# A change to a kernel

A Trainium2 kernel in raw Bass. Each change is traced through the code before it is run; then its result is given, and at the end why.

## The inputs

From the reference program:

~~~python
D_MODEL = 2048
BATCH = 1
SEQ = 256
DEPTH = 1
FOX_HEADS = 8
FOX_HEAD_DIM = 128
FOX_WIDTH = FOX_HEADS * FOX_HEAD_DIM
SWA_Q_HEADS = 16
SWA_KV_HEADS = 2
SWA_HEAD_DIM = 64
SWA_WIDTH = SWA_Q_HEADS * SWA_HEAD_DIM
SWA_KV_WIDTH = SWA_KV_HEADS * SWA_HEAD_DIM
WINDOW = 128
Q_BLOCK = 128
ROPE_THETA = 10000.0
PLE_DIM = 256
NORM_EPS = 1e-6
SPLIT_SIZES = (
    FOX_WIDTH,
    FOX_WIDTH,
    FOX_WIDTH,
    FOX_WIDTH,
    FOX_HEADS,
    SWA_WIDTH,
    SWA_KV_WIDTH,
    SWA_KV_WIDTH,
    SWA_WIDTH,
    D_MODEL,
    D_MODEL,
)
N_IN = sum(SPLIT_SIZES)
kernel_name = "fox_swa_sink_gated_hybrid"
_drawn_inputs = setup_inputs
def setup_inputs(seed: int = 0) -> dict:
    key = jax.random.key(seed)
    ks = jax.random.split(key, 16)
    f32 = jnp.float32
    x = jax.random.normal(ks[0], (BATCH, SEQ, D_MODEL), f32)
    p = jax.random.normal(ks[1], (DEPTH, BATCH, SEQ, PLE_DIM), f32)
    offset = jax.random.randint(ks[2], (BATCH, 1), 0, 1024, dtype=jnp.int32)
    positions = (offset + jnp.arange(SEQ, dtype=jnp.int32)[None, :]).astype(jnp.int32)
    pre_norm_g = 1.0 + 0.05 * jax.random.normal(ks[3], (DEPTH, D_MODEL), f32)
    w_in = jax.random.normal(ks[4], (DEPTH, D_MODEL, N_IN), f32) * D_MODEL ** -0.5
    b_forget = jax.random.uniform(ks[5], (DEPTH, FOX_HEADS), f32, 1.0, 4.0)
    sinks = 0.5 * jax.random.normal(ks[6], (DEPTH, SWA_Q_HEADS), f32)
    w_o_fox = jax.random.normal(ks[7], (DEPTH, FOX_WIDTH, D_MODEL), f32) * FOX_WIDTH ** -0.5
    w_o_swa = jax.random.normal(ks[8], (DEPTH, SWA_WIDTH, D_MODEL), f32) * SWA_WIDTH ** -0.5
    w_out = jax.random.normal(ks[9], (DEPTH, D_MODEL, D_MODEL), f32) * D_MODEL ** -0.5
    post_norm_g = 1.0 + 0.05 * jax.random.normal(ks[10], (DEPTH, D_MODEL), f32)
    w_ple = jax.random.normal(ks[11], (DEPTH, PLE_DIM, D_MODEL), f32) * PLE_DIM ** -0.5
    w_ple_gate = jax.random.normal(ks[12], (DEPTH, D_MODEL, D_MODEL), f32) * D_MODEL ** -0.5
    return {"x": x, "p": p, "positions": positions, "pre_norm_g": pre_norm_g, "w_in": w_in,
            "b_forget": b_forget, "sinks": sinks, "w_o_fox": w_o_fox, "w_o_swa": w_o_swa,
            "w_out": w_out, "post_norm_g": post_norm_g, "w_ple": w_ple, "w_ple_gate": w_ple_gate}
def setup_inputs(seed=0):
    import zlib
    import numpy as np
    out = dict(_drawn_inputs(seed))
    spreads = {}
    factors = {'sinks': 6.554}
    for name, (base, spread) in spreads.items():
        noise = np.random.default_rng([zlib.crc32(name.encode()), seed]).standard_normal(out[name].shape)
        drawn = base * np.exp(spread * noise) if base else spread * noise
        out[name] = __import__('jax').numpy.asarray(drawn.astype(out[name].dtype))
    for name, factor in factors.items():
        out[name] = (out[name] * factor).astype(out[name].dtype)
    return out
~~~

## The kernel

This version passes the check below. Parts that the changes do not touch are left out, as marked.

~~~python
from contextlib import ExitStack
import numpy as np
import concourse.bass as bass
from concourse import mybir
F32 = mybir.dt.float32
F32R = mybir.dt.float32r
I32 = mybir.dt.int32
ACT = mybir.ActivationFunctionType
ALU = mybir.AluOpType
AX = mybir.AxisListType
P = 128
D_MODEL, SEQ = 2048, 256
FOX_HEADS, FOX_DIM = 8, 128
FOX_WIDTH = FOX_HEADS * FOX_DIM
SWA_HEADS, SWA_KV, SWA_DIM = 16, 2, 64
SWA_WIDTH = SWA_HEADS * SWA_DIM
KV_WIDTH = SWA_KV * SWA_DIM
GROUP = SWA_HEADS // SWA_KV
PLE_DIM = 256
EPS = 1e-6
ROPE_THETA = 10000.0
HALF = SWA_DIM // 2
MASKED = -1e30
NT = SEQ // P
KT = D_MODEL // P
N = 512
UK = 2
RING = 4
NC = D_MODEL // N
UPC = KT // UK
UPO = FOX_WIDTH // P // UK
_SIZES = (FOX_WIDTH,) * 4 + (FOX_HEADS, SWA_WIDTH, KV_WIDTH, KV_WIDTH, SWA_WIDTH, D_MODEL, D_MODEL)
C_QA, C_KA, C_VA, C_ZA, C_F, C_QB, C_KB, C_VB, C_ZB, C_GA, C_GB = np.cumsum((0,) + _SIZES[:-1]).tolist()
KVF = 2 * KV_WIDTH + FOX_HEADS
CHUNKS = [("kvf", 0, C_KB), ("qb", 0, C_QB), ("qb", 1, C_QB + N), ("zb", 0, C_ZB), ("zb", 1, C_ZB + N)]
# ... lines 36 to 38 left out
NCH = len(CHUNKS)
U_MIX = NCH * UPC
MIX_UNITS = 2 * UPC + 2 * UPO
E0, E1 = 1, NC - 1
U_E0 = U_MIX + NC * MIX_UNITS
U_OUT = U_E0 + E0
U_E1 = U_OUT + NC * UPC
U_GATE = U_E1 + E1
U_END = U_GATE + NC * UPC
G_MIX = NCH
G_E0 = G_MIX + 4 * NC
G_OUT = G_E0 + E0
G_E1 = G_OUT + NC
G_GATE = G_E1 + E1
HEADS = SWA_HEADS + FOX_HEADS
SCORES_AT = [5 * UPC + 2 * h for h in range(SWA_HEADS)] + [72, 76, 80, 84, 101, 103, 105, 107]
HEAD_AT = {u: h for h, u in enumerate(SCORES_AT)}
DECAY_AT = 14
BIAS_AT = 22
T_USES = [(12, "kbT", 0), (20, "qbT", 0), (21, "qbT", 1), (28, "qbT", 2), (29, "qbT", 3), (31, "pT", 0),
# ... lines 59 to 64 left out
T_INDEX = {use[1:]: i for i, use in enumerate(T_USES)}
T_AT = {}
for _u in T_USES:
    T_AT.setdefault(_u[0], []).append(_u[1:])
T_MIX = len(T_USES)
T_XN = T_MIX + 2 * NC
# ... lines 71 to 73 left out
ROUND = 12582912.0
PI_BELOW = 3.1415925
def build(nc, x, p, positions, pre_norm_g, w_in, b_forget, sinks, w_o_fox, w_o_swa, w_out, post_norm_g,
          w_ple, w_ple_gate, inv_freq, out):
    ctx = ExitStack()
    def sb(name, shape, dt=F32, stack=ctx):
        return stack.enter_context(nc.sbuf_tensor(name, shape, dt))
    def sem(name):
        return ctx.enter_context(nc.semaphore(name))
    with ctx:
# ... lines 84 to 91 left out
        g1T = sb("g1T", [P, KT])
        sumsq = sb("sumsq", [P, NT])
        rms = sb("rms", [P, 5, NT])
        sumsq2 = sb("sumsq2", [P, NC, NT])
        rms2 = sb("rms2", [P, 3, NT])
        with ExitStack() as early:
            x_in = sb("x_in", [P, NT, D_MODEL], stack=early)
# ... lines 99 to 101 left out
            x_new = sb("x_new", [P, NT, D_MODEL], stack=late)
# ... lines 103 to 133 left out
        sg = sb("sg", [P, 2, NT, N])
# ... lines 135 to 137 left out
        g2_sb = sb("g2_sb", [P, D_MODEL])
        decay_rows = probsT[0:FOX_HEADS, 0, :]
        acc = [ctx.enter_context(nc.psum_tensor(f"acc{i}", [P, NT, N], F32)) for i in range(2)]
        tp = [ctx.enter_context(nc.psum_tensor(f"tp{i}", [P, N], F32)) for i in range(2)]
        sc = ctx.enter_context(nc.psum_tensor("sc", [P, N], F32))
        ov = ctx.enter_context(nc.psum_tensor("ov", [P, N], F32))
        four = [tp[0], tp[1], sc, ov]
        w_loaded = [sem(f"w_loaded{i}") for i in range(RING)]
        hi_ready, lo_ready, unit_done = sem("hi_ready"), sem("lo_ready"), sem("unit_done")
        acc_out = [sem("acc_out0"), sem("acc_out1")]
        t_done = sem("t_done")
        t_out = [sem("t_out0"), sem("t_out1")]
        x_loaded = [sem(f"x_loaded{i}") for i in range(4)]
        g1_loaded, pos_loaded, small_loaded, p_loaded = sem("g1_loaded"), sem("pos_loaded"), sem("small_loaded"), sem("p_loaded")
        late_loaded = [sem("x_res_loaded"), sem("g2_loaded")]
        ident_ready, masks_ready, const_ready = sem("ident_ready"), sem("masks_ready"), sem("const_ready")
# ... lines 154 to 166 left out
        merged_ready = sem("merged_ready")
        sq_ready = sem("sq_ready")
# ... lines 169 to 171 left out
        decay_dram = nc.dram_tensor("decay_dram", (FOX_HEADS, 3 * P), F32, kind="Internal").ap()
        x_v = x.rearrange("b (t p) d -> p (b t) d", p=P)
# ... lines 174 to 180 left out
        def width(u):
            return KVF if isinstance(u, int) and u < UPC else N
        def loaded(slot, turn_):
            if isinstance(turn_, int) and turn_ < UPC // RING:
                return 32 * (turn_ + 1)
            return turn_ * 16 + 16 + 16 * (UPC // RING)
        def t_bank(i):
            return tp[i % 2]
        def left(eng, g):
            eng.wait_ge(acc_out[g % 2], g // 2 + 1)
        def t_left(eng, i):
            eng.wait_ge(t_out[i % 2], i // 2 + 1)
        block = ctx.enter_context(nc.Block())
        @block.sync
        def _(sp):
            def load(u, slot, view, k, cols):
                count = sp.lower_val(u - RING + 1)
                dma = sp.dma_start(w_st[:, slot, :, :], view[:, k:k + UK, cols])
                dma.wait_op(lo_ready, count, "sem-ge")
                dma.then_inc(w_loaded[slot], 16)
            for t in range(NT):
                sp.dma_start(x_in[:, t, 0:N], x_v[:, t, 0:N]).then_inc(x_loaded[0], 16)
            for u in range(UPC):
                if u >= RING:
                    sp.wait_ge(lo_ready, u - RING + 1)
                s, k = u % RING, UK * u
                sp.dma_start(w_st[:, s, :, 0:2 * KV_WIDTH],
                             w_in_v[:, k:k + UK, C_KB:C_KB + 2 * KV_WIDTH]).then_inc(w_loaded[s], 16)
                sp.dma_start(w_st[:, s, :, 2 * KV_WIDTH:KVF],
                             w_in_v[:, k:k + UK, C_F:C_F + FOX_HEADS]).then_inc(w_loaded[s], 16)
                if u < 3:
                    for t in range(NT):
                        cols = slice((u + 1) * N, (u + 2) * N)
                        sp.dma_start(x_in[:, t, cols], x_v[:, t, cols]).then_inc(x_loaded[u + 1], 16)
            for c in range(1, NCH):
                for j in range(UPC):
                    load(c * UPC + j, j % RING, w_in_v, UK * j, slice(CHUNKS[c][2], CHUNKS[c][2] + N))
            with sp.Fori(0, NC) as i:
                u = i * MIX_UNITS + U_MIX
                for j in range(UPC):
                    load(u + j, j % RING, w_in_v, UK * j, bass.ds(i * N + C_GA, N))
                for j in range(UPC):
                    load(u + (UPC + j), j % RING, w_in_v, UK * j, bass.ds(i * N + C_GB, N))
                for j in range(UPO):
                    load(u + (2 * UPC + j), j % RING, swa_v, UK * j, bass.ds(i * N, N))
                for j in range(UPO):
                    load(u + (2 * UPC + UPO + j), j % RING, fox_v, UK * j, bass.ds(i * N, N))
            for n in range(E0):
                load(U_E0 + n, (U_E0 + n) % RING, ple_w, 0, slice(n * N, (n + 1) * N))
            with sp.Fori(0, NC) as i:
                u = i * UPC + U_OUT
                for j in range(UPC):
                    load(u + j, (U_OUT + j) % RING, out_w, UK * j, bass.ds(i * N, N))
                    if j == UPC - 2:
                        sp.dma_start(x_res[:, :, bass.ds(i * N, N)], x_v[:, :, bass.ds(i * N, N)]).then_inc(late_loaded[0], 16)
                        sp.dma_start(g2_sb[:, bass.ds(i * N, N)],
                                     post_norm_g[0, bass.ds(i * N, N)].partition_broadcast(P)).then_inc(late_loaded[1], 16)
            for n in range(E1):
                load(U_E1 + n, (U_E1 + n) % RING, ple_w, 0, slice((E0 + n) * N, (E0 + n + 1) * N))
            with sp.Fori(0, NC) as i:
                u = i * UPC + U_GATE
                for j in range(UPC):
                    load(u + j, j % RING, gate_w, UK * j, bass.ds(i * N, N))
            sp.wait_ge(result_ready, NC)
            sp.dma_start(out_v[:, :, (NC - 1) * N:], sg[:, (NC - 1) % 2, :, :]).then_inc(stored[(NC - 1) % 2], 16)
            for s in stored:
                sp.wait_ge(s, 16 * NC // 2)
        @block.gpsimd
        def _(pool):
# ... lines 250 to 274 left out
            for c in range(3):
# ... lines 276 to 299 left out
                if c:
                    pool.tensor_tensor(rot[:, :, :], rtmp[:, :, :], rot[:, :, :], ALU.add).then_inc(rope_done, 1)
                else:
                    for kv in range(SWA_KV):
# ... lines 304 to 310 left out
            pool.tensor_tensor(rms2[:, 2, :], rms2[:, 0, :], rms2[:, 1, :], ALU.pow).then_inc(pow2_ready, 1)
        @block.scalar
        def _(act):
            act.dma_start(pos_i[:, :], positions).then_inc(pos_loaded, 16)
            act.dma_start(inv_sb[:, :], inv_freq.partition_broadcast(P)).then_inc(pos_loaded, 16)
            act.dma_start(g1T[:, :], pre_norm_g).then_inc(g1_loaded, 16)
            act.dma_start(bf_sb[:, :], b_forget[0].partition_broadcast(P)).then_inc(small_loaded, 16)
            act.dma_start(sink_sb[:, :], sinks[0].partition_broadcast(P)).then_inc(small_loaded, 16)
            act.dma_start(p_in[:, :, :], p.rearrange("a b (t p) d -> p (a b t) d", p=P)).then_inc(p_loaded, 16)
            act.wait_ge(angle_ready, 1)
            act.activation(trig[:, 0:2, :, :], ang[:, :, :, :], ACT.Sin).then_inc(trig_ready, 1)
            def w_high(u, slot, turn_):
                act.wait_ge(w_loaded[slot], loaded(slot, turn_))
                if not isinstance(u, int) or u >= RING:
                    act.wait_ge(unit_done, u - RING + 1)
                w = width(u)
                act.activation(w_hi[:, slot, :, 0:w], w_st[:, slot, :, 0:w], ACT.Copy).then_inc(hi_ready, 1)
            def x_high(j):
                act.wait_ge(xT_done, j + 1)
                for k in range(2):
                    r_ = act.activation(hT_hi[:, 2 * j + k, :], four[j % 4][:, k * SEQ:(k + 1) * SEQ], ACT.Copy,
                                        scale=g1T[:, 2 * j + k:2 * j + k + 1])
                r_.then_inc(hT_hi_ready, 1)
            def evacuate(c):
                what, g, _ = CHUNKS[c]
                a = acc[c % 2]
                act.wait_ge(unit_done, UPC * (c + 1))
                if what == "kvf":
                    act.wait_ge(r_ready, 1)
# ... lines 340 to 366 left out
            def exps(h):
                act.wait_ge(neg_max, h + 1)
                b = probs[:, h % 2, :]
                for t, cols in ((0, slice(0, P)), (1, slice(P, 3 * P))):
                    r_ = act.activation(b[:, cols], b[:, cols], ACT.Exp, bias=row[:, 1, h, t:t + 1],
                                        accum_out=row[:, 2, h, t:t + 1])
                if h < SWA_HEADS:
                    r_ = act.activation(row[:, 3, h, :], row[:, 1, h, :], ACT.Exp, bias=sink_sb[:, h:h + 1])
                r_.then_inc(exp_done, 1)
# ... lines 376 to 390 left out
                    act.activation(dst[:, 2 * n:2 * n + 2, :], src[:, :].rearrange("p (k s) -> p k s", s=SEQ),
                                   ACT.Copy, scale=scale).then_inc(t_out[i % 2], 1)
            def after(u):
                if u < 4:
                    x_high(u + 4)
                if u in (1, 2):
                    t = u - 1
                    act.activation((sza, szb)[t][:, :, :], x_in[:, t, :].rearrange("p (a n) -> p a n", a=NT), ACT.Square,
                                   accum_out=sumsq[:, t:t + 1]).then_inc(sumsq_ready, 1)
                if u % UPC == UPC - 1 and u < U_MIX:
                    evacuate(u // UPC)
                if u == 8:
                    act.wait_ge(f_step, 3)
                    act.activation(fg[:, 2, :, :], fg[:, 1, :, :], ACT.Exp, scale=-1.0).then_inc(f_exp, 1)
                if u == 9:
                    act.wait_ge(f_one, 1)
                    act.activation(fg[:, 3, :, :], fg[:, 2, :, :], ACT.Ln).then_inc(f_ln, 1)
                if u == DECAY_AT:
                    act.wait_ge(decay_done, 1)
                    act.activation(decay_rows, sc[0:FOX_HEADS, 0:3 * P], ACT.Copy).then_inc(decay_copied, 1)
                if u == DECAY_AT + 1:
                    act.wait_ge(decay_copied, 1)
                    act.dma_start(decay_dram[:, :], decay_rows).then_inc(decay_stored, 16)
                if u == DECAY_AT + 3:
                    act.wait_ge(decay_stored, 16)
                    act.dma_start(bias[:, :, :], decay_dram.partition_broadcast(P)).then_inc(decay_spread, 16)
                if u - 1 in HEAD_AT:
                    exps(HEAD_AT[u - 1])
                for use in T_AT.get(u, ()):
                    copy_out(*use)
            def gate_tanh(slot_g):
                for t in range(NT):
                    r_ = act.activation(sg[:, slot_g, t, :], acc[(G_MIX + slot_g) % 2][:, t, :], ACT.Tanh,
                                        scale=rms[:, 3, t:t + 1])
                r_.then_inc(acc_out[(G_MIX + slot_g) % 2], 1)
            def merged_high(i, s):
                n = T_MIX + s
                act.wait_ge(t_done, i * 2 + (n + 1))
                act.activation(mT_hi[:, bass.ds(i * 4 + 2 * s, 2), :] if not isinstance(i, int) else mT_hi[:, 4 * i + 2 * s:4 * i + 2 * s + 2, :],
                               t_bank(n)[:, :].rearrange("p (k s) -> p k s", s=SEQ), ACT.Copy, scale=0.5).then_inc(hi_part, 1)
            def mix(i):
                u = i * MIX_UNITS + U_MIX
                turn_ = i * (MIX_UNITS // RING) + (U_MIX // RING)
                for j in range(MIX_UNITS):
                    w_high(u + (j + RING), j % RING, turn_ + (j // RING + 1))
                    if isinstance(i, int):
                        after(u + j)
                    if not isinstance(i, int) and j == 1:
                        for s in range(2):
                            merged_high(i - 1, s)
                    if j in (UPC - 1, 2 * UPC - 1):
                        which = j // UPC
                        act.wait_ge(unit_done, u + (j + 1))
                        gate_tanh(which)
            for u in range(RING):
                if u == 0:
                    act.wait_ge(g1_loaded, 16)
                x_high(u)
                w_high(u, u, 0)
            for u in range(U_MIX):
                w_high(u + RING, u % RING, u // RING + 1)
                after(u)
            mix(0)
            with act.Fori(1, NC) as i:
                mix(i)
            def last_tanh(n):
                g = G_GATE + n
                act.wait_ge(unit_done, U_GATE + UPC * (n + 1))
                if n >= 2:
                    act.wait_ge(stored[n % 2], 16 * (n // 2))
                act.activation(sg[:, n % 2, :, :], acc[g % 2][:, :, :], ACT.Tanh, scale=0.5).then_inc(acc_out[g % 2], 1)
            for u in range(U_E0, U_END):
                if u + RING < U_END:
                    w_high(u + RING, u % RING, u // RING + 1)
                if u < U_OUT or U_E1 <= u < U_GATE:
                    n = u - U_E0 if u < U_OUT else E0 + u - U_E1
                    g = G_E0 + n if n < E0 else G_E1 + n - E0
                    act.wait_ge(unit_done, u + 1)
                    act.activation(ple[:, :, n * N:(n + 1) * N], acc[g % 2][:, :, :], ACT.Copy, scale=0.5).then_inc(acc_out[g % 2], 1)
                if u == U_OUT - 1:
                    for s in range(2):
                        merged_high(NC - 1, s)
                if U_OUT <= u < U_E1 and (u - U_OUT) % UPC == UPC - 1:
                    n = (u - U_OUT) // UPC
                    act.wait_ge(unit_done, u + 1)
                    for t in range(NT):
                        r_ = act.activation(sg[:, 0, t, :], acc[(G_OUT + n) % 2][:, t, :], ACT.Square,
                                            accum_out=sumsq2[:, n, t:t + 1])
                    r_.then_inc(sq_ready, 1)
                for j in XN_AT.get(u, ()):
                    i = T_XN + j
                    act.wait_ge(t_done, i + 1)
                    act.activation(hT_hi[:, 2 * j:2 * j + 2, :], t_bank(i)[:, :].rearrange("p (k s) -> p k s", s=SEQ),
# ... lines 484 to 486 left out
                if u >= U_GATE + UPC and (u - U_GATE) % UPC == 1:
                    n = (u - U_GATE) // UPC - 1
                    act.wait_ge(result_ready, n + 1)
                    act.dma_start(out_v[:, :, n * N:(n + 1) * N], sg[:, n % 2, :, :]).then_inc(stored[n % 2], 16)
        @block.vector
        def _(dve):
# ... lines 493 to 504 left out
            dve.wait_ge(angle_step, 3)
            dve.tensor_scalar(turn[:, :, :, :], turn[:, :, :, :], ROUND, -ROUND, ALU.add, ALU.add).then_inc(angle_step, 1)
            for n, part in enumerate((TWO_PI_1, TWO_PI_2, TWO_PI_3)):
                dve.wait_ge(angle_step, 4 + n)
# ... lines 509 to 516 left out
            def w_low(u, slot):
                dve.wait_ge(hi_ready, u + 1)
                w = width(u)
                dve.tensor_tensor(w_lo[:, slot, :, 0:w], w_st[:, slot, :, 0:w], w_hi[:, slot, :, 0:w].bitcast(F32),
                                  ALU.subtract).then_inc(lo_ready, 1)
            def x_low(j):
                dve.wait_ge(hT_hi_ready, j + 1)
                for k in range(2):
                    kk = 2 * j + k
                    r_ = dve.scalar_tensor_tensor(out=hT_lo[:, kk, :], in0=four[j % 4][:, k * SEQ:(k + 1) * SEQ],
                                                  scalar=g1T[:, kk:kk + 1], in1=hT_hi[:, kk, :].bitcast(F32),
                                                  op0=ALU.mult, op1=ALU.subtract)
                r_.then_inc(hT_ready, 1)
            def split_low(dst_lo, dst_hi, n_hi, i, scale=1.0):
                dve.wait_ge(hi_part, n_hi)
                w = dst_hi.shape[1] * SEQ
                dve.scalar_tensor_tensor(out=dst_lo, in0=t_bank(i)[:, 0:w].rearrange("p (k s) -> p k s", s=SEQ), scalar=scale,
                                         in1=dst_hi.bitcast(F32), op0=ALU.mult, op1=ALU.subtract).then_inc(t_out[i % 2], 1)
            def silu(c):
                what, g, _ = CHUNKS[c]
                n = [i for i, x_ in enumerate(CHUNKS) if x_[0] in ("zb", "za")].index(c)
                v = (szb if what == "zb" else sza)[:, :, g * N:(g + 1) * N]
                dve.wait_ge(z_tanh, n + 1)
                dve.scalar_tensor_tensor(out=v, in0=v, scalar=1.0, in1=acc[c % 2][:, :, :], op0=ALU.add,
                                         op1=ALU.mult).then_inc(acc_out[c % 2], 1)
# ... lines 542 to 556 left out
            def denominators(h):
                dve.wait_ge(exp_done, h + 1)
                which = 2
                if h < SWA_HEADS:
                    dve.tensor_tensor(row[:, 4, h, :], row[:, 2, h, :], row[:, 3, h, :], ALU.add).then_inc(den_ready, 1)
                    dve.wait_ge(den_ready, h + 1)
                    which = 4
                dve.reciprocal(row[:, 5, h, :], row[:, which, h, :]).then_inc(rec_ready, 1)
                dve.wait_ge(rec_ready, h + 1)
                dve.tensor_tensor(row[:, 5, h, :], row[:, 5, h, :], rms[:, 3, :], ALU.mult).then_inc(inv_ready, 1)
            def gated_values(h):
                fox = h >= SWA_HEADS
# ... lines 569 to 582 left out
                r_.then_inc(y_ready, 1)
            splits = [use[1:] for use in T_USES if use[1] in ("y", "pT")]
            def after(u):
                if u < 4:
                    x_low(u + 4)
                if u == 3:
                    dve.wait_ge(sumsq_ready, 2)
                    dve.tensor_scalar(rms[:, 0, :], sumsq[:, :], 1.0 / D_MODEL, EPS, ALU.mult, ALU.add).then_inc(ms_ready, 1)
                if u == 5:
                    dve.wait_ge(pow_ready, 1)
                    dve.tensor_scalar(rms[:, 3, :], rms[:, 2, :], 0.5, None, ALU.mult)
                    dve.tensor_scalar(rms[:, 4, :], rms[:, 2, :], FOX_DIM ** -0.5, None, ALU.mult).then_inc(r_ready, 1)
                if u == UPC - 1:
                    left(dve, 0)
                    dve.wait_ge(small_loaded, 32)
                    for t in range(NT):
                        r_ = dve.tensor_tensor(fg[:, 0, t, :], fg[:, 0, t, :], bf_sb[:, :], ALU.add)
                    r_.then_inc(f_step, 1)
                    dve.wait_ge(f_step, 1)
                    dve.tensor_scalar(fg[:, 1, :, :], fg[:, 0, :, :], -1.0, None, ALU.mult).then_inc(f_step, 1)
                    dve.wait_ge(f_step, 2)
                    dve.tensor_tensor(fg[:, 1, :, :], fg[:, 0, :, :], fg[:, 1, :, :], ALU.max).then_inc(f_step, 1)
                    dve.tensor_scalar(log_f[:, :, :], fg[:, 0, :, :], 0.0, None, ALU.min).then_inc(f_step, 1)
                if u == 8:
                    dve.wait_ge(f_exp, 1)
                    dve.tensor_scalar(fg[:, 2, :, :], fg[:, 2, :, :], 1.0, None, ALU.add).then_inc(f_one, 1)
                if u == 10:
                    dve.wait_ge(f_ln, 1)
                    dve.wait_ge(f_step, 4)
                    dve.tensor_tensor(log_f[:, :, :], log_f[:, :, :], fg[:, 3, :, :], ALU.subtract).then_inc(log_f_ready, 1)
                if u == BIAS_AT:
                    dve.wait_ge(decay_spread, 16)
                    dve.wait_ge(masks_ready, 7)
                    dve.tensor_tensor(bias[:, :, :], bias[:, :, :], mask[:, 0:1, :].to_broadcast([P, FOX_HEADS, 3 * P]),
                                      ALU.add).then_inc(bias_ready, 1)
                if u in HEAD_AT:
                    softmax_max(HEAD_AT[u])
                if u - 2 in HEAD_AT:
                    denominators(HEAD_AT[u - 2])
                if u - 3 in HEAD_AT:
                    gated_values(HEAD_AT[u - 3])
                for what, n in T_AT.get(u, ()):
                    if what in ("y", "pT"):
                        i = T_INDEX[(what, n)]
                        hi, lo = (pT_hi[:, :, :], pT_lo[:, :, :]) if what == "pT" else (yT_hi[:, n:n + 1, :], yT_lo[:, n:n + 1, :])
                        split_low(lo, hi, splits.index((what, n)) + 1, i)
                if u % UPC == UPC - 1 and u < U_MIX and CHUNKS[u // UPC][0] in ("zb", "za"):
                    silu(u // UPC)
            def merged_low(i, s):
                n = T_MIX + s
                if isinstance(i, int):
                    lo, hi = (m[:, 4 * i + 2 * s:4 * i + 2 * s + 2, :] for m in (mT_lo, mT_hi))
                else:
                    lo, hi = (m[:, bass.ds(i * 4 + 2 * s, 2), :] for m in (mT_lo, mT_hi))
                split_low(lo, hi, i * 2 + (len(splits) + s + 1), n, 0.5)
            def mix(i):
                u = i * MIX_UNITS + U_MIX
                for j in range(MIX_UNITS):
                    w_low(u + (j + RING), j % RING)
                    if isinstance(i, int):
                        after(u + j)
                    if not isinstance(i, int) and j == 1:
                        for s in range(2):
                            merged_low(i - 1, s)
                    for g, last in ((1, 2 * UPC + UPO - 1), (0, MIX_UNITS - 1)):
                        if j == last:
                            n = (G_MIX + g) // 2 + 1
                            dve.wait_ge(unit_done, u + (j + 1))
                            dve.wait_ge(acc_out[(G_MIX + g) % 2], i * 2 + n)
                            bank = (G_MIX + 3 - g) % 2
                            dve.scalar_tensor_tensor(out=sg[:, g, :, :], in0=sg[:, g, :, :], scalar=1.0, in1=acc[bank][:, :, :],
                                                     op0=ALU.add, op1=ALU.mult).then_inc(acc_out[bank], 1)
                    if j == MIX_UNITS - 1:
                        for g in (2, 3):
                            dve.wait_ge(acc_out[(G_MIX + g) % 2], i * 2 + ((G_MIX + g) // 2 + 1))
                        dve.tensor_tensor(sg[:, 0, :, :], sg[:, 0, :, :], sg[:, 1, :, :], ALU.add).then_inc(merged_ready, 1)
            for u in range(RING):
                x_low(u)
                w_low(u, u)
            for u in range(U_MIX):
                w_low(u + RING, u % RING)
                after(u)
            mix(0)
            with dve.Fori(1, NC) as i:
                mix(i)
            def x_piece(j):
                cols = slice(2 * P * j, 2 * P * (j + 1))
                for t in range(NT):
                    r_ = dve.scalar_tensor_tensor(out=x_new[:, t, cols], in0=x_new[:, t, cols], scalar=rms2[:, 2, t:t + 1],
                                                  in1=x_res[:, t, cols], op0=ALU.mult, op1=ALU.add)
                r_.then_inc(xn_ready, 1)
            for u in range(U_E0, U_END):
# ... lines 675 to 679 left out
                if U_OUT <= u < U_E1 and (u - U_OUT) % UPC == UPC - 1:
                    n = (u - U_OUT) // UPC
                    g = G_OUT + n
                    dve.wait_ge(late_loaded[1], 16 * (n + 1))
                    dve.wait_ge(sq_ready, n + 1)
                    for t in range(NT):
                        r_ = dve.tensor_tensor(x_new[:, t, n * N:(n + 1) * N], acc[g % 2][:, t, :], g2_sb[:, n * N:(n + 1) * N],
                                               ALU.mult)
                    r_.then_inc(acc_out[g % 2], 1)
                if u == U_E1 - 1:
                    dve.tensor_reduce(rms2[:, 0, :], sumsq2[:, :, :].rearrange("p n t -> p t n"), AX.X, ALU.add).then_inc(ms2_step, 1)
                    dve.wait_ge(ms2_step, 1)
                    dve.tensor_scalar(rms2[:, 0, :], rms2[:, 0, :], 1.0 / D_MODEL, EPS, ALU.mult, ALU.add).then_inc(ms2_step, 1)
                    dve.wait_ge(pow2_ready, 1)
                    dve.wait_ge(late_loaded[0], 16 * NC)
                    left(dve, G_OUT + NC - 2)
                    left(dve, G_OUT + NC - 1)
                    x_piece(0)
                    x_piece(1)
                for j in XN_AT.get(u, ()):
                    i = T_XN + j
                    split_low(hT_lo[:, 2 * j:2 * j + 2, :], hT_hi[:, 2 * j:2 * j + 2, :],
                              len(splits) + 2 * NC + j + 1, i)
                if U_GATE - 2 <= u < U_GATE + UPC - 4:
                    x_piece(u - U_GATE + 4)
                if u >= U_GATE and (u - U_GATE) % UPC == UPC - 1:
                    n = (u - U_GATE) // UPC
                    cols = slice(n * N, (n + 1) * N)
# ... lines 708 to 711 left out
                    dve.scalar_tensor_tensor(out=v, in0=v, scalar=1.0, in1=ple[:, :, cols], op0=ALU.add,
                                             op1=ALU.mult).then_inc(gate_step, 1)
                    dve.wait_ge(gate_step, n + 1)
                    dve.tensor_tensor(v, v, x_new[:, :, cols], ALU.add).then_inc(result_ready, 1)
        @block.tensor
        def _(pe):
            def x_transposes(j):
                if j >= 4:
                    pe.wait_ge(hT_ready, j - 3)
                pe.wait_ge(x_loaded[j // 2], 32)
                for k in range(2):
                    for t in range(NT):
                        r_ = pe.transpose(four[j % 4][:, (2 * k + t) * P:(2 * k + t + 1) * P],
                                          x_in[:, t, (2 * j + k) * P:(2 * j + k + 1) * P], ident[:, :])
                r_.then_inc(xT_done, 1)
            def unit(u, slot, bank, lhs_hi, lhs_lo, k0, first, last, w=N):
                pe.wait_ge(lo_ready, u + 1)
                for k in range(UK):
                    for t in range(NT):
                        hi = lhs_hi[:, k0 + k, t * P:(t + 1) * P]
                        lo = lhs_lo[:, k0 + k, t * P:(t + 1) * P]
                        o = bank[:, t, 0:w]
                        pe.matmul(o, hi, w_hi[:, slot, k, 0:w], start=(first and k == 0), stop=False)
                        pe.matmul(o, hi, w_lo[:, slot, k, 0:w], start=False, stop=False)
                        r_ = pe.matmul(o, lo, w_hi[:, slot, k, 0:w], start=False, stop=(last and k == UK - 1))
                r_.then_inc(unit_done, 1)
            def transposes(what, n):
                i = T_INDEX[(what, n)]
# ... lines 740 to 760 left out
            def decay():
                pe.wait_ge(log_f_ready, 1)
                pe.wait_ge(masks_ready, 7)
                pe.matmul(sc[0:FOX_HEADS, 0:3 * P], log_f[:, 0, :], tri[:, :], start=True, stop=False)
                pe.matmul(sc[0:FOX_HEADS, 2 * P:3 * P], log_f[:, 1, :], tri[:, 0:P], start=False,
                          stop=True).then_inc(decay_done, 1)
# ... lines 767 to 798 left out
                pe.matmul(ov[:, d:2 * d], pT[:, P:2 * P], v[:, 0, c:c + d], start=True, stop=False)
                pe.matmul(ov[:, d:2 * d], pT[:, 2 * P:3 * P], v[:, 1, c:c + d], start=False, stop=True).then_inc(pv_done, 1)
            def after(u):
                if u < 4:
                    x_transposes(u + 4)
                if u == DECAY_AT:
                    decay()
                if u - 3 in HEAD_AT:
                    values(HEAD_AT[u - 3])
                if u in HEAD_AT:
                    scores(HEAD_AT[u])
                for use in T_AT.get(u, ()):
                    transposes(*use)
            def group_start(g_slot, uses):
                pe.wait_ge(acc_out[g_slot], uses)
            pe.wait_ge(ident_ready, 1)
            for j in range(4):
                x_transposes(j)
            for u in range(U_MIX):
                c, j = u // UPC, u % UPC
# ... lines 819 to 822 left out
                unit(u, u % RING, acc[c % 2], hT_hi, hT_lo, UK * j, j == 0, j == UPC - 1, width(u))
                after(u)
            def merged_transposes(i):
                pe.wait_ge(merged_ready, i + 1)
                for s in range(2):
                    n = T_MIX + s
                    pe.wait_ge(t_out[n % 2], i + n // 2)
                    for k in range(2):
                        for t in range(NT):
                            r_ = pe.transpose(t_bank(n)[:, (2 * k + t) * P:(2 * k + t + 1) * P],
                                              sg[:, 0, t, (2 * s + k) * P:(2 * s + k + 1) * P], ident[:, :])
                    r_.then_inc(t_done, 1)
            def mix(i):
                u = i * MIX_UNITS + U_MIX
                for j in range(MIX_UNITS):
                    if j < 2 * UPC:
                        g, jj, n_units, k_off, hi, lo = j // UPC, j % UPC, UPC, 0, hT_hi, hT_lo
                    else:
                        g, jj, n_units = 2 + (j - 2 * UPC) // UPO, (j - 2 * UPC) % UPO, UPO
                        k_off, hi, lo = 8 * (g - 2), yT_hi, yT_lo
                        if isinstance(i, int) and jj == 0:
                            t_left(pe, T_INDEX[("y", SWA_HEADS // 2 - 1 if g == 2 else SWA_HEADS // 2 + FOX_HEADS - 1)])
                    if jj == 0:
                        group_start((G_MIX + g) % 2, i * 2 + (G_MIX + g) // 2)
                    unit(u + j, j % RING, acc[(G_MIX + g) % 2], hi, lo, k_off + UK * jj, jj == 0, jj == n_units - 1)
                    if isinstance(i, int):
                        after(u + j)
                    elif j == 1:
                        merged_transposes(i - 1)
# ... lines 852 to 858 left out
            with pe.Fori(0, NC // 2) as i:
                for half in range(2):
                    u = i * (2 * UPC) + (U_OUT + half * UPC)
                    g = G_OUT + half
                    group_start(g % 2, i + g // 2)
                    for j in range(UPC):
                        if half == 0 and j == UPC - 2:
                            for n in (T_XN - 2, T_XN - 1):
                                t_left(pe, n)
                        unit(u + j, (U_OUT + j) % RING, acc[g % 2], mT_hi, mT_lo, UK * j, j == 0, j == UPC - 1)
            def x_new_transposes(j):
                i = T_XN + j
                pe.wait_ge(xn_ready, j + 1)
                pe.wait_ge(t_out[i % 2], i // 2)
                for k in range(2):
                    for t in range(NT):
                        r_ = pe.transpose(t_bank(i)[:, (2 * k + t) * P:(2 * k + t + 1) * P],
                                          x_new[:, t, (2 * j + k) * P:(2 * j + k + 1) * P], ident[:, :])
                r_.then_inc(t_done, 1)
            for n in range(E1):
                group_start((G_E1 + n) % 2, (G_E1 + n) // 2)
                unit(U_E1 + n, (U_E1 + n) % RING, acc[(G_E1 + n) % 2], pT_hi, pT_lo, 0, True, True)
            x_new_transposes(0)
            x_new_transposes(1)
            group_start(G_GATE % 2, G_GATE // 2)
            for j in range(UPC):
                t_left(pe, T_XN + j)
# ... lines 886 to 890 left out
                group_start(g % 2, g // 2)
                for j in range(UPC):
                    unit(U_GATE + n * UPC + j, j % RING, acc[g % 2], hT_hi, hT_lo, UK * j, j == 0, j == UPC - 1)
XN_AT = {U_GATE - 1: (0, 1)}
for _j in range(2, UPC):
    XN_AT[U_GATE + _j - 2] = (_j,)
_INS = ["x", "p", "positions", "pre_norm_g", "w_in", "b_forget", "sinks", "w_o_fox", "w_o_swa", "w_out",
        "post_norm_g", "w_ple", "w_ple_gate"]
def kernel(**inputs):
    import concourse.bacc as bacc
    from concourse.bass_utils import run_bass_kernel_spmd
    nc = bacc.Bacc("TRN2", target_bir_lowering=False, num_devices=1)
    arrays = {f"in_{n}": np.ascontiguousarray(inputs[n]) for n in _INS}
    for n in ("in_positions", "in_pre_norm_g"):
        arrays[n] = np.ascontiguousarray(arrays[n].reshape(-1, P).T)
    arrays["in_inv_freq"] = np.float32(ROPE_THETA) ** (-np.arange(HALF, dtype=np.float32) / np.float32(HALF))
    args = [nc.dram_tensor(n, a.shape, mybir.dt.from_np(a.dtype), kind="ExternalInput").ap() for n, a in arrays.items()]
    out = nc.dram_tensor("out_y", (1, SEQ, D_MODEL), F32, kind="ExternalOutput").ap()
    build(nc, *args, out)
    r = run_bass_kernel_spmd(nc, [arrays], core_ids=[0])
    return r.results[0]["out_y"]
~~~

## The check

Each version is built for the chip and then run in the instruction-level simulator with its race detector on. The run must end, and the outputs must be finite and agree with the reference within bounds. A version can fail by a data race, a semaphore race, a deadlock, NaN or inf, wrong values, a read of memory that it has not written, or a refusal by the build. The simulator fills memory that was never written with NaN and refuses most reads of bytes that still belong to an earlier tile.

## Change 1, to the kernel above

~~~diff
--- before.py
+++ after.py
@@ -147,7 +147,7 @@
         acc_out = [sem("acc_out0"), sem("acc_out1")]
         t_done = sem("t_done")
         t_out = [sem("t_out0"), sem("t_out1")]
-        x_loaded = [sem(f"x_loaded{i}") for i in range(4)]
+        x_loaded = [sem(f"x_loaded{i}") for i in range(UPC)]
         g1_loaded, pos_loaded, small_loaded, p_loaded = sem("g1_loaded"), sem("pos_loaded"), sem("small_loaded"), sem("p_loaded")
         late_loaded = [sem("x_res_loaded"), sem("g2_loaded")]
         ident_ready, masks_ready, const_ready = sem("ident_ready"), sem("masks_ready"), sem("const_ready")
@@ -198,9 +198,9 @@
                 dma = sp.dma_start(w_st[:, slot, :, :], view[:, k:k + UK, cols])
                 dma.wait_op(lo_ready, count, "sem-ge")
                 dma.then_inc(w_loaded[slot], 16)
-            for t in range(NT):
-                sp.dma_start(x_in[:, t, 0:N], x_v[:, t, 0:N]).then_inc(x_loaded[0], 16)
             for u in range(UPC):
+                cols = slice(u * UK * P, (u + 1) * UK * P)
+                sp.dma_start(x_in[:, :, cols], x_v[:, :, cols]).then_inc(x_loaded[u], 16)
                 if u >= RING:
                     sp.wait_ge(lo_ready, u - RING + 1)
                 s, k = u % RING, UK * u
@@ -208,10 +208,6 @@
                              w_in_v[:, k:k + UK, C_KB:C_KB + 2 * KV_WIDTH]).then_inc(w_loaded[s], 16)
                 sp.dma_start(w_st[:, s, :, 2 * KV_WIDTH:KVF],
                              w_in_v[:, k:k + UK, C_F:C_F + FOX_HEADS]).then_inc(w_loaded[s], 16)
-                if u < 3:
-                    for t in range(NT):
-                        cols = slice((u + 1) * N, (u + 2) * N)
-                        sp.dma_start(x_in[:, t, cols], x_v[:, t, cols]).then_inc(x_loaded[u + 1], 16)
             for c in range(1, NCH):
                 for j in range(UPC):
                     load(c * UPC + j, j % RING, w_in_v, UK * j, slice(CHUNKS[c][2], CHUNKS[c][2] + N))
@@ -311,9 +307,9 @@
             pool.tensor_tensor(rms2[:, 2, :], rms2[:, 0, :], rms2[:, 1, :], ALU.pow).then_inc(pow2_ready, 1)
         @block.scalar
         def _(act):
+            act.dma_start(g1T[:, :], pre_norm_g).then_inc(g1_loaded, 16)
             act.dma_start(pos_i[:, :], positions).then_inc(pos_loaded, 16)
             act.dma_start(inv_sb[:, :], inv_freq.partition_broadcast(P)).then_inc(pos_loaded, 16)
-            act.dma_start(g1T[:, :], pre_norm_g).then_inc(g1_loaded, 16)
             act.dma_start(bf_sb[:, :], b_forget[0].partition_broadcast(P)).then_inc(small_loaded, 16)
             act.dma_start(sink_sb[:, :], sinks[0].partition_broadcast(P)).then_inc(small_loaded, 16)
             act.dma_start(p_in[:, :, :], p.rearrange("a b (t p) d -> p (a b t) d", p=P)).then_inc(p_loaded, 16)
@@ -391,10 +387,10 @@
                     act.activation(dst[:, 2 * n:2 * n + 2, :], src[:, :].rearrange("p (k s) -> p k s", s=SEQ),
                                    ACT.Copy, scale=scale).then_inc(t_out[i % 2], 1)
             def after(u):
-                if u < 4:
-                    x_high(u + 4)
-                if u in (1, 2):
-                    t = u - 1
+                if u in (4, 5):
+                    t = u - 4
+                    for x_part in x_loaded:
+                        act.wait_ge(x_part, 16)
                     act.activation((sza, szb)[t][:, :, :], x_in[:, t, :].rearrange("p (a n) -> p a n", a=NT), ACT.Square,
                                    accum_out=sumsq[:, t:t + 1]).then_inc(sumsq_ready, 1)
                 if u % UPC == UPC - 1 and u < U_MIX:
@@ -445,9 +441,12 @@
             for u in range(RING):
                 if u == 0:
                     act.wait_ge(g1_loaded, 16)
-                x_high(u)
+                if u < 2:
+                    x_high(u)
                 w_high(u, u, 0)
             for u in range(U_MIX):
+                if u < UPC - 2:
+                    x_high(u + 2)
                 w_high(u + RING, u % RING, u // RING + 1)
                 after(u)
             mix(0)
@@ -477,7 +476,8 @@
                         r_ = act.activation(sg[:, 0, t, :], acc[(G_OUT + n) % 2][:, t, :], ACT.Square,
                                             accum_out=sumsq2[:, n, t:t + 1])
                     r_.then_inc(sq_ready, 1)
-                for j in XN_AT.get(u, ()):
+                if U_GATE - 2 <= u < U_GATE + UPC - 2:
+                    j = u - U_GATE + 2
                     i = T_XN + j
                     act.wait_ge(t_done, i + 1)
                     act.activation(hT_hi[:, 2 * j:2 * j + 2, :], t_bank(i)[:, :].rearrange("p (k s) -> p k s", s=SEQ),
@@ -583,12 +583,10 @@
                 r_.then_inc(y_ready, 1)
             splits = [use[1:] for use in T_USES if use[1] in ("y", "pT")]
             def after(u):
-                if u < 4:
-                    x_low(u + 4)
-                if u == 3:
+                if u == 5:
                     dve.wait_ge(sumsq_ready, 2)
                     dve.tensor_scalar(rms[:, 0, :], sumsq[:, :], 1.0 / D_MODEL, EPS, ALU.mult, ALU.add).then_inc(ms_ready, 1)
-                if u == 5:
+                if u == 6:
                     dve.wait_ge(pow_ready, 1)
                     dve.tensor_scalar(rms[:, 3, :], rms[:, 2, :], 0.5, None, ALU.mult)
                     dve.tensor_scalar(rms[:, 4, :], rms[:, 2, :], FOX_DIM ** -0.5, None, ALU.mult).then_inc(r_ready, 1)
@@ -638,12 +636,6 @@
             def mix(i):
                 u = i * MIX_UNITS + U_MIX
                 for j in range(MIX_UNITS):
-                    w_low(u + (j + RING), j % RING)
-                    if isinstance(i, int):
-                        after(u + j)
-                    if not isinstance(i, int) and j == 1:
-                        for s in range(2):
-                            merged_low(i - 1, s)
                     for g, last in ((1, 2 * UPC + UPO - 1), (0, MIX_UNITS - 1)):
                         if j == last:
                             n = (G_MIX + g) // 2 + 1
@@ -655,11 +647,23 @@
                     if j == MIX_UNITS - 1:
                         for g in (2, 3):
                             dve.wait_ge(acc_out[(G_MIX + g) % 2], i * 2 + ((G_MIX + g) // 2 + 1))
-                        dve.tensor_tensor(sg[:, 0, :, :], sg[:, 0, :, :], sg[:, 1, :, :], ALU.add).then_inc(merged_ready, 1)
+                        for s in range(2):
+                            half = slice(s * N // 2, (s + 1) * N // 2)
+                            dve.tensor_tensor(sg[:, 0, :, half], sg[:, 0, :, half], sg[:, 1, :, half],
+                                              ALU.add).then_inc(merged_ready, 1)
+                    w_low(u + (j + RING), j % RING)
+                    if isinstance(i, int):
+                        after(u + j)
+                    if not isinstance(i, int) and j == 1:
+                        for s in range(2):
+                            merged_low(i - 1, s)
             for u in range(RING):
-                x_low(u)
+                if u < 2:
+                    x_low(u)
                 w_low(u, u)
             for u in range(U_MIX):
+                if u < UPC - 2:
+                    x_low(u + 2)
                 w_low(u + RING, u % RING)
                 after(u)
             mix(0)
@@ -681,12 +685,12 @@
                     n = (u - U_OUT) // UPC
                     g = G_OUT + n
                     dve.wait_ge(late_loaded[1], 16 * (n + 1))
-                    dve.wait_ge(sq_ready, n + 1)
-                    for t in range(NT):
-                        r_ = dve.tensor_tensor(x_new[:, t, n * N:(n + 1) * N], acc[g % 2][:, t, :], g2_sb[:, n * N:(n + 1) * N],
-                                               ALU.mult)
-                    r_.then_inc(acc_out[g % 2], 1)
+                    dve.wait_ge(unit_done, u + 1)
+                    dve.tensor_tensor(x_new[:, :, n * N:(n + 1) * N], acc[g % 2][:, :, :],
+                                      g2_sb[:, n * N:(n + 1) * N].unsqueeze(1).to_broadcast([P, NT, N]),
+                                      ALU.mult).then_inc(acc_out[g % 2], 1)
                 if u == U_E1 - 1:
+                    dve.wait_ge(sq_ready, NC)
                     dve.tensor_reduce(rms2[:, 0, :], sumsq2[:, :, :].rearrange("p n t -> p t n"), AX.X, ALU.add).then_inc(ms2_step, 1)
                     dve.wait_ge(ms2_step, 1)
                     dve.tensor_scalar(rms2[:, 0, :], rms2[:, 0, :], 1.0 / D_MODEL, EPS, ALU.mult, ALU.add).then_inc(ms2_step, 1)
@@ -696,12 +700,13 @@
                     left(dve, G_OUT + NC - 1)
                     x_piece(0)
                     x_piece(1)
-                for j in XN_AT.get(u, ()):
+                if U_GATE - 2 <= u < U_GATE + UPC - 2:
+                    j = u - U_GATE + 2
                     i = T_XN + j
                     split_low(hT_lo[:, 2 * j:2 * j + 2, :], hT_hi[:, 2 * j:2 * j + 2, :],
                               len(splits) + 2 * NC + j + 1, i)
-                if U_GATE - 2 <= u < U_GATE + UPC - 4:
-                    x_piece(u - U_GATE + 4)
+                if U_GATE - 3 <= u < U_GATE + UPC - 5:
+                    x_piece(u - U_GATE + 5)
                 if u >= U_GATE and (u - U_GATE) % UPC == UPC - 1:
                     n = (u - U_GATE) // UPC
                     cols = slice(n * N, (n + 1) * N)
@@ -718,7 +723,7 @@
             def x_transposes(j):
                 if j >= 4:
                     pe.wait_ge(hT_ready, j - 3)
-                pe.wait_ge(x_loaded[j // 2], 32)
+                pe.wait_ge(x_loaded[j], 16)
                 for k in range(2):
                     for t in range(NT):
                         r_ = pe.transpose(four[j % 4][:, (2 * k + t) * P:(2 * k + t + 1) * P],
@@ -799,8 +804,8 @@
                 pe.matmul(ov[:, d:2 * d], pT[:, P:2 * P], v[:, 0, c:c + d], start=True, stop=False)
                 pe.matmul(ov[:, d:2 * d], pT[:, 2 * P:3 * P], v[:, 1, c:c + d], start=False, stop=True).then_inc(pv_done, 1)
             def after(u):
-                if u < 4:
-                    x_transposes(u + 4)
+                if u < UPC - 2:
+                    x_transposes(u + 2)
                 if u == DECAY_AT:
                     decay()
                 if u - 3 in HEAD_AT:
@@ -812,7 +817,7 @@
             def group_start(g_slot, uses):
                 pe.wait_ge(acc_out[g_slot], uses)
             pe.wait_ge(ident_ready, 1)
-            for j in range(4):
+            for j in range(2):
                 x_transposes(j)
             for u in range(U_MIX):
                 c, j = u // UPC, u % UPC
@@ -823,8 +828,8 @@
                 unit(u, u % RING, acc[c % 2], hT_hi, hT_lo, UK * j, j == 0, j == UPC - 1, width(u))
                 after(u)
             def merged_transposes(i):
-                pe.wait_ge(merged_ready, i + 1)
                 for s in range(2):
+                    pe.wait_ge(merged_ready, i * 2 + (s + 1))
                     n = T_MIX + s
                     pe.wait_ge(t_out[n % 2], i + n // 2)
                     for k in range(2):
@@ -861,6 +866,8 @@
                     u = i * (2 * UPC) + (U_OUT + half * UPC)
                     g = G_OUT + half
                     group_start(g % 2, i + g // 2)
+                    if half == 1:
+                        pe.wait_ge(sq_ready, i * 2 + 1)
                     for j in range(UPC):
                         if half == 0 and j == UPC - 2:
                             for n in (T_XN - 2, T_XN - 1):
@@ -875,11 +882,12 @@
                         r_ = pe.transpose(t_bank(i)[:, (2 * k + t) * P:(2 * k + t + 1) * P],
                                           x_new[:, t, (2 * j + k) * P:(2 * j + k + 1) * P], ident[:, :])
                 r_.then_inc(t_done, 1)
+            pe.wait_ge(sq_ready, NC)
             for n in range(E1):
                 group_start((G_E1 + n) % 2, (G_E1 + n) // 2)
                 unit(U_E1 + n, (U_E1 + n) % RING, acc[(G_E1 + n) % 2], pT_hi, pT_lo, 0, True, True)
-            x_new_transposes(0)
-            x_new_transposes(1)
+                if U_E1 + n >= U_GATE - 2:
+                    x_new_transposes(U_E1 + n - U_GATE + 2)
             group_start(G_GATE % 2, G_GATE // 2)
             for j in range(UPC):
                 t_left(pe, T_XN + j)
@@ -891,9 +899,6 @@
                 group_start(g % 2, g // 2)
                 for j in range(UPC):
                     unit(U_GATE + n * UPC + j, j % RING, acc[g % 2], hT_hi, hT_lo, UK * j, j == 0, j == UPC - 1)
-XN_AT = {U_GATE - 1: (0, 1)}
-for _j in range(2, UPC):
-    XN_AT[U_GATE + _j - 2] = (_j,)
 _INS = ["x", "p", "positions", "pre_norm_g", "w_in", "b_forget", "sinks", "w_o_fox", "w_o_swa", "w_out",
         "post_norm_g", "w_ple", "w_ple_gate"]
 def kernel(**inputs):
~~~

### Trace

1. Hunks in diff order.
 - `x_loaded` grows from 4 to UPC = 8 semaphores.
 - SP loads `x_in` as 8 pieces of 256 columns, +16 each.
 - The `g1T` DMA moves first on ACT.
 - ACT: Squares move to u = 4, 5 with `x_loaded` waits; `x_high` runs two units ahead; `hT_hi` refills use j = u - U_GATE + 2.
 - DVE: the rms steps move to u = 5, 6; in `mix`, the `sg` work precedes `w_low`; the merge add becomes two halves, each incrementing `merged_ready`; `x_low` moves likewise.
 - DVE output phase: `sq_ready` gives way to `unit_done` before one `x_new` multiply from `acc`; `sq_ready >= NC` comes before the reduce; `x_piece` moves one unit earlier.
 - PE: `x_transposes` two ahead; new `merged_ready` counts; `sq_ready` waits; the first two x_new transposes spread over E1 units. `XN_AT` is removed.

2. Constants. UPC = 8, UPO = 4, MIX_UNITS = 24. The chunk list is partly hidden; five are printed, and the widths of the remaining fox streams suggest NCH = 13. That gives U_MIX = 104, U_E0 = 200, U_OUT = 201, U_E1 = 233, U_GATE = 236 and G_OUT = 30. The bank alternation below does not depend on 13 exactly.

3. x loads. Piece u covers columns 256u to 256u+255. `x_transposes(j)` reads (2j+k)*128, the same columns, after `x_loaded[j]` reaches 16 from its single DMA. Piece 7 is issued after SP's wait at u = 6, `lo_ready >= 3`; units 0 to 2 need only x pieces 0 to 2, loaded earlier. `g1_loaded` is still waited for before `x_high(0)`.

4. Does the two-ahead pipeline stall? PE transposes 0 and 1, then after unit 0 piece 2, after unit 1 piece 3, after unit 5 piece 7. Piece 4 goes to `four[0]` and waits `hT_ready >= 1`, which `x_low(0)` gives. ACT at u = 0 runs `x_high(2)` (needs `xT_done` 3), then `w_high(4)` (needs `unit_done` 1). Unit 1 needs pieces and weights from the prologue; unit 2 needs `x_low(2)`, at DVE's u = 0. At u = 5, `x_high(7)` and `x_low(7)` follow PE's after(5), ahead of unit 7. No cycle. Lines 819 to 822, which hold PE's waits before a unit, are left out and unchanged.

5. Are the Squares ordered after their input? Each waits all eight x semaphores at 16. DVE waits `sumsq_ready >= 2` at u = 5 after `w_low(9)`; ACT reaches that Square after `w_high(9)`. `r_ready` then follows at u = 6, and `evacuate(0)` wants it at u = 7. Ordered.

6. Moved `w_low` in `mix`. At j = 19 DVE waits `unit_done >= u + 20`; unit u+19 needs `w_low(u+19)`, made at j = 15. At j = 23 it waits u + 24; `w_low(u+23)` was made at j = 19 after that trip's `sg` operation. The next iteration's unit 0 was prepared at j = 20. Both waits can be met.

7. Merge halves. s = 0 adds columns 0:256 and s = 1 adds 256:512. PE reads (2s+k)*128 after `merged_ready >= 2i + s + 1`: 1, 2 for i = 0 and 7, 8 for i = 3. ACT's next tanh into `sg` waits on units issued after both transposes, so the buffer reuse remains ordered.

8. x_new. `x_piece(2)` is at 233 and piece 7 at 238. PE transposes 0 after unit 234 and 1 after unit 235; pieces 0 and 1 were made at u = 232. ACT and DVE take j = 0 at 234, j = 1 at 235, and j = 7 at 241. Gate unit 236 waits `t_left(T_XN)`, supplied at 234. The order of `hi_part` increments is unchanged. Lines 886 to 890 are hidden, so later transposes are not traced there.

9. Output phase, reuse by PE. Is `acc` overwritten while ACT squares it? Group 2 reuses `acc[0]` from group 0. PE's half 1 of i = 0 waits `sq_ready >= 1` beforehand. Group 3 waits `2*1+1 = 3`, above the 2 it needs. E1 units wait for 4, and DVE's reduce waits for 4. These replace the WAR protection that the removed DVE wait gave.

10. Output phase, ACT against DVE. For n = 0, ACT waits `unit_done >= u + 1` and runs Square on `acc[0][:, t, :]`, t = 0 then 1. DVE now waits `late_loaded[1]` and the same `unit_done >= u + 1`, then runs `tensor_tensor(x_new[:, :, ...], acc[g % 2][:, :, :], ...)`. Each `acc[..][:, t, :]` is 512 fp32, one 2 KiB bank, on all 128 partitions. Before, `sq_ready >= n + 1` put DVE after both Squares. Does another wait restore it? `w_low(u+4)` needs only `hi_ready` from a `w_high` that ACT issues before the Square. `late_loaded` is a DMA. The new PE waits ahead of a group's last unit cover only earlier groups' Squares, and DVE's `sq_ready >= NC` comes at u = 232, after the last multiply. None closes it.

11. What that overlap means. Both accesses are reads, so no bytes are changed under either. The Trainium skill's PSUM page nevertheless states that ScalarE and VectorE reads of the same bank and quadrant at once raise `PSUM_COLLISION` and return mostly wrong data. All four quadrants of both banks are shared here, for n = 0 through 3, and both engines are released by the same final matmul. ACT starts at t = 0 and DVE also starts at t = 0.

12. Operands. The broadcast `g2_sb` view is SBUF [P, NT, N] with step 0, and `acc` is the only PSUM tensor input; the output is fp32 SBUF. Two shared 4 KiB-per-partition operands of one shape are acceptable. Eight x semaphores add only four.

13. Weighing. Counts, slots and pipelines hold. The one fault found is the unordered ACT and DVE access to the banks of `acc` in the output groups, first met at the end of group G_OUT. The uncertainty is whether the check counts two reads as a bank conflict. The forecast is a PSUM bank conflict, with a pass the alternative if only pairs with a write are reported.

Verdict before the run: it fails with a data race (chance of passing: 42 in 100).

### Result

The version failed with a data race.

~~~text
PsumBankConflict: PSUM bank conflict (core 0): DVE READ(acc0) and the earlier Activation READ(acc0) both use PSUM bank 0, partitions 0-31, and nothing orders them: the earlier instruction is Activation instruction #417 and engine DVE is only synchronized with Activation instructions through #416.
Prior Instruction I-1512 : ACT Activation wait:S[unit_done]>=209 out=[dt.float32@sg_set:[[2048, 128], [1, 512]], dt.float32@sumsq2_set:[[8, 128], [1, 1]]] in=[dt.float32@acc0_set:[[1024, 128], [1, 512]], 0, 1, 0] func=ActivationFunctionType.Square 
Current Instruction I-2697 : DVE TensorTensor wait:S[unit_done]>=209 out=[dt.float32@x_new_set:[[4096, 128], [2048, 2], [1, 512]]] in=[dt.float32@acc0_set:[[1024, 128], [1, 1024]], dt.float32@g2_sb_set:[[2048, 128], [0, 2], [1, 512]]] op=AluOpType.mult  update:S[acc_out0]++1
~~~

## Trying a fix

Step 10 found this fault: DVE I-2697 multiplies from acc0 beside Activation I-1512, the Square #417 into `sumsq2`. Both carry `unit_done` >= 209, which orders each after PE only. DVE must again wait for `sq_ready` n + 1, which also covers that final matmul.

~~~diff
--- before.py
+++ after.py
@@ -686,5 +686,5 @@
                     g = G_OUT + n
                     dve.wait_ge(late_loaded[1], 16 * (n + 1))
-                    dve.wait_ge(unit_done, u + 1)
+                    dve.wait_ge(sq_ready, n + 1)
                     dve.tensor_tensor(x_new[:, :, n * N:(n + 1) * N], acc[g % 2][:, :, :],
                                       g2_sb[:, n * N:(n + 1) * N].unsqueeze(1).to_broadcast([P, NT, N]),
~~~

`sq_ready` rises once per group, on the Square for t = 1, so the merged multiply follows both bank reads for n = 0 to 3. ACT's Square needs nothing from that multiply, so no cycle arises, and the PE waits keep their counts. The remaining risk is a second fault behind this one, in the earlier x_new transposes or the gate phase, where some lines are left out. Those counts traced clean, so a pass is likely. Chance of passing: 88 in 100.

The patched version passed the check.

The run confirms the restored order, though the patched version was not run on a chip. This cures the fault and gives up DVE's multiply beside the Squares. The cause's "must" is too strong: an increment per Square and a wait per half would do. The PE waits on `sq_ready` are now redundant, since `acc_out` follows both Squares. The forecast's "Those counts traced clean" overstates: step 8 left later transposes untraced. No hunk was tested alone.

## Why change 1 failed

The deciding rule is in the Trainium skill's PSUM page: ScalarE and VectorE may not read one bank and quadrant at once, even though neither changes a byte. Before the change `dve.wait_ge(sq_ready, n + 1)` kept them apart, since the increment sits on the second Square of each group. A chip would be exposed to harm whenever the reads overlap; not run on one.

The trace in hindsight. Step 10 decided it, and step 11 tied it to the rule on two readers. The result settles the doubt left in step 13: the check does count two reads of one bank as a conflict. Step 2's inferred NCH = 13 rested on left-out chunk lines; the printed count of 209 confirms it, since 8 * 13 + 96 + 1 + 8 = 209. Step 9 correctly held that the new PE waits keep PE from overwriting `acc` under the Square. Steps 4 and 8 leaned on unchanged left-out lines, and the patched version keeps those parts of the change.

To carry over. When a change lets VectorE start on the matmul's semaphore instead of ScalarE's, check whether both read the same PSUM bank and quadrant; two reads need an order too, or different banks or quadrants.
